# A change to a kernel

A Trainium2 kernel in raw Bass. Each change is traced through the code before it is run; then its result is given, and at the end why.

## The inputs

From the reference program:

~~~python
D_MODEL = 1024
BATCH = 1
SEQ = 256
DEPTH = 2
D_MIX = D_MODEL
POOL_WIDTH = D_MIX // 4
POOL_WINDOWS = (2, 4, 8, 16)
POOL_GROUP = POOL_WIDTH // len(POOL_WINDOWS)
QK_NOPE = 128
QK_ROPE = 64
V_HEAD = 128
ATTN_WIDTH = D_MIX - POOL_WIDTH
N_HEADS = ATTN_WIDTH // V_HEAD
Q_LORA = 384
KV_LORA = 256
IN_WIDTH = POOL_WIDTH + Q_LORA + KV_LORA + QK_ROPE
ROPE_THETA = 10000.0
Q_BLOCK = 128
N_EXPERTS = 64
TOP_K = 8
N_GROUPS = 8
TOPK_GROUPS = 4
D_EXPERT = D_MODEL // 4
ROUTED_SCALE = 2.5
DISPATCH_BLOCK = 256
DEEPNORM_ALPHA = (2.0 * DEPTH) ** 0.25
DEEPNORM_BETA = (8.0 * DEPTH) ** -0.25
LN_EPS = 1e-5
RMS_EPS = 1e-6
kernel_name = "hybrid_pool_mla_moe_deepnorm_adaln"
_drawn_inputs = setup_inputs
def setup_inputs(seed: int = 0) -> dict:
    key = jax.random.key(seed)
    ks = jax.random.split(key, 26)
    L, D, E, F = DEPTH, D_MODEL, N_EXPERTS, D_EXPERT
    def nrm(k, shape, scale):
        return jax.random.normal(k, shape, jnp.float32) * scale
    return {
        "x": nrm(ks[0], (BATCH, SEQ, D), 1.0),
        "c": nrm(ks[1], (BATCH, D), 1.0),
        "positions": (jnp.arange(SEQ, dtype=jnp.int32)[None, :]
                      + jax.random.randint(ks[2], (BATCH, 1), 0, 4096, dtype=jnp.int32)),
        "w_ada": nrm(ks[3], (L, D, 6 * D), D ** -0.5),
        "b_ada": nrm(ks[4], (L, 6 * D), 0.01),
        "w_in": nrm(ks[5], (L, D, IN_WIDTH), D ** -0.5),
        "q_norm_g": 1.0 + nrm(ks[6], (L, Q_LORA), 0.01),
        "kv_norm_g": 1.0 + nrm(ks[7], (L, KV_LORA), 0.01),
        "w_uq": nrm(ks[8], (L, Q_LORA, N_HEADS * (QK_NOPE + QK_ROPE)), Q_LORA ** -0.5),
        "w_ukv": nrm(ks[9], (L, KV_LORA, N_HEADS * (QK_NOPE + V_HEAD)), KV_LORA ** -0.5),
        "w_pool": nrm(ks[10], (L, len(POOL_WINDOWS), POOL_GROUP, POOL_GROUP), POOL_GROUP ** -0.5),
        "pool_scale": 1.0 + nrm(ks[11], (L, POOL_WIDTH), 0.1),
        "w_out": nrm(ks[12], (L, D_MIX, D), DEEPNORM_BETA * D_MIX ** -0.5),
        "ln1_g": 1.0 + nrm(ks[13], (L, D), 0.01),
        "ln1_b": nrm(ks[14], (L, D), 0.01),
        "w_router": nrm(ks[15], (L, D, E), D ** -0.5),
        "router_bias": nrm(ks[16], (L, E), 0.01),
        "w_exp_gate": nrm(ks[17], (L, E, D, F), D ** -0.5),
        "w_exp_up": nrm(ks[18], (L, E, D, F), D ** -0.5),
        "w_exp_down": nrm(ks[19], (L, E, F, D), DEEPNORM_BETA * F ** -0.5),
        "w_sh_gate": nrm(ks[20], (L, D, F), D ** -0.5),
        "w_sh_up": nrm(ks[21], (L, D, F), D ** -0.5),
        "w_sh_down": nrm(ks[22], (L, F, D), DEEPNORM_BETA * F ** -0.5),
        "ln2_g": 1.0 + nrm(ks[23], (L, D), 0.01),
        "ln2_b": nrm(ks[24], (L, D), 0.01),
    }
def setup_inputs(seed=0):
    import zlib
    import numpy as np
    out = dict(_drawn_inputs(seed))
    spreads = {}
    factors = {'q_norm_g': 7.072, 'kv_norm_g': 4.11}
    for name, (base, spread) in spreads.items():
        noise = np.random.default_rng([zlib.crc32(name.encode()), seed]).standard_normal(out[name].shape)
        drawn = base * np.exp(spread * noise) if base else spread * noise
        out[name] = __import__('jax').numpy.asarray(drawn.astype(out[name].dtype))
    for name, factor in factors.items():
        out[name] = (out[name] * factor).astype(out[name].dtype)
    return out
~~~

## The kernel

This version passes the check below. Parts that the changes do not touch are left out, as marked.

~~~python
from contextlib import ExitStack
import numpy as np
import concourse.bass as bass
# ... lines 4 to 9 stand in the diff
AX_X = mybir.AxisListType.X
NT = 2
T = NT * P
D = 1024
KT = D // P
L = 2
# ... lines 16 to 19 left out
H = 6
# ... lines 21 to 23 left out
E, NG, TOPG, TOPK = 64, 8, 4, 8
F = 256
FT = F // P
UNIT = 64
RING = 4
ALPHA = (2.0 * L) ** 0.25
LN_EPS, RMS_EPS = 1e-5, 1e-6
ROUTED = 2.5
SCALE = float(QW) ** -0.5
# ... lines 33 to 54 stand in the diff
    c[:, C_ID:C_ID + P] = np.eye(P)
    causal = np.where(i[:, None] >= i[None, :], 0.0, NEG)
    c[:, C_MASK:C_MASK + P] = causal
    c[:, C_MASK + 2 * P:C_MASK + 3 * P] = causal
    c[:, C_UP:C_UP + P] = i[:, None] < i[None, :]
    c[:, C_ONE:C_ONE + P] = 1.0
# ... lines 61 to 67 stand in the diff
        inside = (t[:, None] <= t[None, :]) & (t[:, None] > t[None, :] - w)
        band[k] = inside / np.minimum(t + 1, w)[None, :] - np.eye(T)
    first = band[:, :P, :].transpose(1, 0, 2).reshape(P, -1)
    second = band[:, P:, P:].transpose(1, 0, 2).reshape(P, -1)
    return c, np.ascontiguousarray(np.concatenate([first, second], axis=1).astype(np.float32))
def decoder_trunk(nc, x, c, positions, w_ada, b_ada, w_in, q_norm_g, kv_norm_g, w_uq, w_ukv, w_pool,
                  pool_scale, w_out, ln1_g, ln1_b, w_router, router_bias, w_exp_gate, w_exp_up,
                  w_exp_down, w_sh_gate, w_sh_up, w_sh_down, ln2_g, ln2_b, consts_dram, band_dram, out):
    mod_dram = nc.dram_tensor("mod_rows", (L, 6 * D), F32, kind="Internal").ap()
    ds = bass.ds
    with ExitStack() as ctx:
        ctx.enter_context(nc.allow_non_contiguous_dma(reason="short vectors laid on partitions"))
        def sb(name, cols, dt=F32, rows=P):
            return ctx.enter_context(nc.sbuf_tensor(name, [rows, cols], dt))
        def sem(name):
# ... lines 83 to 89 stand in the diff
        rows = sb("rows", 5 * D)
        temp = sb("temp", 2 * D)
        const = sb("const", C_N)
        modl = sb("modl", 2 * KT)
        c32 = sb("c32", KT * 32)
# ... lines 95 to 100 stand in the diff
        g_row, lng_row, lnb_row, sc_row, sh_row = (rows[:, i * D:(i + 1) * D] for i in range(5))
# ... lines 102 to 108 stand in the diff
        upper = const[:, C_UP:C_UP + P]
        ones = const[:, C_ONE:C_ONE + P]
        freq = const[:, C_FREQ:C_FREQ + HALF]
        def gate_w(s):
            return ring[:, s * SLOT_W:s * SLOT_W + KT * F].rearrange("p (k f) -> p k f", k=KT)
        def up_w(s):
            return ring[:, s * SLOT_W + KT * F:s * SLOT_W + 2 * KT * F].rearrange("p (k f) -> p k f", k=KT)
        def down_w(s):
            return ring[:, s * SLOT_W + 2 * KT * F:(s + 1) * SLOT_W].rearrange("p (k d) -> p k d", k=FT)
        def gate_up(s):
            return ring[:, s * SLOT_W:s * SLOT_W + 2 * KT * F].rearrange("p (q k f) -> p q k f", q=2, k=KT)
        ada = [ring[:, s * ADA_W:(s + 1) * ADA_W].rearrange("p (g n) -> p g n", g=4) for s in range(ADA_BUFS)]
# ... lines 121 to 133 left out
        latT3 = carve(5 * T).rearrange("p (k t) -> p k t", k=5)
        band_sb = carve(len(WINDOWS) * (T + P))
        band0 = band_sb[:, 0:len(WINDOWS) * T].rearrange("p (g t) -> p g t", t=T)
        band1 = band_sb[:, len(WINDOWS) * T:].rearrange("p (g t) -> p g t", t=P)
        tmT3 = carve(2 * T).rearrange("p (g t) -> p g t", g=2)
        wpool3 = carve(2 * 64).rearrange("p (g d) -> p g d", g=2)
        assert at[0] <= RING * SLOT_W
# ... lines 141 to 145 left out
        sP = temp[:, 0:768].rearrange("p (b n) -> p b n", b=2)
        PT = temp[:, 768:1536].rearrange("p (b n) -> p b n", b=2)
        junk = temp[:, 1536:1536 + QL]
        mt = [0]
        def moe(n):
            mt[0] += n
# ... lines 152 to 172 stand in the diff
        score = rt(0).rearrange("p (j e) -> p j e", j=NT)
        choice = rt(128).rearrange("p (j e) -> p j e", j=NT)
        top2 = rt(256)
        gs = rt(384, NT * NG).rearrange("p (j g) -> p j g", j=NT)
        grank = rt(400, NT * NG).rearrange("p (j g) -> p j g", j=NT)
        cmp1 = rt(512).rearrange("p (j a b) -> p j a b", j=NT, a=NG)
        cmp2 = rt(640).rearrange("p (j a b) -> p j a b", j=NT, a=NG)
        masked = rt(768).rearrange("p (j e) -> p j e", j=NT)
        top8 = rt(896, NT * 8).rearrange("p (j e) -> p j e", j=NT)
        gsum = rt(912, NT)
        grec = rt(914, NT)
        kcnt = temp[0:1, 1024:1024 + E]
# ... lines 185 to 190 stand in the diff
        eps_rms = small[:, 5:6]
        bn = small[:, 16:40].rearrange("p (j s) -> p j s", j=NT)
        mv = small[:, 40:44].rearrange("p (j s) -> p j s", j=NT)
        std = small[:, 44:46]
        rstd = small[:, 46:48]
        nmr = small[:, 48:50]
# ... lines 197 to 203 left out
        cs = sb("cs", NT * ROPE)
# ... lines 205 to 210 left out
        ps = ctx.enter_context(nc.psum_tensor("ps", [P, 8, 512], F32))
        acc3 = ps[:, 0:4, :].rearrange("p (j h) n -> p j h n", j=NT)
        B_F, B_T, B_0, B_1 = 4, 5, 6, 7
        names = """consts_in x_in c_in pos_in eps_set cT_done c32_ready bias_in ada_done mod_val_ready
        modT_done modl_ready mod_written
        rope_ready layer_ready xT_done xT_ready win_in proj_done projA_ready projD_ready ssq_ready std_ready
        lat_ready krp_ready band_in tm_done tm_ready lat_done latT_ready krT_done krT_ready vec_in wpool_in pool_done
        pool_ready w2_in jobs_done jobsA_ready jobsD_ready qr_ready qrT_done qrT_ready scores_done s_ready
# ... lines 219 to 226 stand in the diff
        ada_used = [sem(f"ada_used{i}") for i in range(ADA_BUFS)]
        w_landed = [sem(f"w_landed{i}") for i in range(RING)]
        w_free = [sem(f"w_free{i}") for i in range(RING)]
        def passed(eng):
            eng.sem_inc(s["waits_passed"], 1)
# ... lines 232 to 237 stand in the diff
                eng.sem_inc(s[n], B0)
            for n in twice.split():
                eng.sem_inc(s[n], 2 * B0)
            for one in ones:
                eng.sem_inc(one, 1)
        @block.sync
        def _(sp):
            sp.dma_start(c8, c.rearrange("b (k p) -> (b k) p", p=P)).then_inc(s["c_in"], 16)
            sp.dma_start(const[:, :], consts_dram).then_inc(s["consts_in"], 16)
            sp.dma_start(posi, positions.rearrange("b (j p) -> p (b j)", p=P)).then_inc(s["pos_in"], 16)
            sp.dma_start(x3, x.rearrange("b (j p) d -> p (b j) d", p=P)).then_inc(s["x_in"], 16)
            def ada_tiles(l, first, end):
                for t in range(first, end):
                    part, kt = divmod(t, KT)
                    sp.wait_ge(ada_used[t % ADA_BUFS], l * ADA_USES + t // ADA_BUFS + 1)
                    src = w_ada[ds(l, 1), kt * P:(kt + 1) * P, part * ADA_W:(part + 1) * ADA_W]
                    sp.dma_start(ada[t % ADA_BUFS], src.rearrange("a p (g n) -> p (a g) n", g=4)).then_inc(ada_landed[t % ADA_BUFS], 16)
            def ada_bias(l, part):
                src = b_ada[ds(l, 1), part * ADA_W:(part + 1) * ADA_W]
                for g in range(4):
                    sp.dma_start(mod_bias[part][32 * g:32 * g + 32, :],
                                 src[:, g * 512:(g + 1) * 512].to_broadcast([32, 512])).then_inc(s["bias_in"], 16)
            def store_mod(l, part):
                sp.wait_ge(s["mod_val_ready"], l * 3 + part + 1)
                dst = mod_dram[ds(l, 1), part * ADA_W:(part + 1) * ADA_W].rearrange("a (g n) -> (a g) n", g=4)
                sp.dma_start(dst, mod_val[part][0:P:32, :]).then_inc(s["mod_written"], 16)
                sp.wait_ge(s["mod_written"], (l * 2 + part) * 16)
            def lay(w, l):
                return w[ds(l, 1)]
            def expert(slot, l, e):
                sp.dma_start(gate_w(slot), w_exp_gate[ds(l, 1), ds(e, 1)].rearrange("a b (p k) f -> p (a b k) f", k=KT)).then_inc(w_landed[slot], 16)
                sp.dma_start(up_w(slot), w_exp_up[ds(l, 1), ds(e, 1)].rearrange("a b (p k) f -> p (a b k) f", k=KT)).then_inc(w_landed[slot], 16)
                sp.dma_start(down_w(slot), w_exp_down[ds(l, 1), ds(e, 1)].rearrange("a b (k p) d -> p (a b k) d", p=P)).then_inc(w_landed[slot], 16)
            def row(dst, src, sm_):
                sp.dma_start(dst, src.to_broadcast([P, D])).then_inc(sm_, 16)
            with sp.Fori(0, L) as l:
                def mod_row(dst, m, sm_):
                    row(dst, mod_dram[ds(l, 1), m * D:(m + 1) * D], sm_)
                sp.wait_ge(s["sh_free"], l + 1)
                ada_bias(l, 0)
                for k in range(2):
                    sp.wait_ge(w_free[k], l * (E // RING) + 1)
# ... lines 280 to 291 left out
                for g in range(2):
                    sp.dma_start(wpool3[:, g, :], w_pool[ds(l, 1), 2 * g:2 * g + 2].rearrange("a g c d -> (a g c) d")).then_inc(s["wpool_in"], 16)
                sp.dma_start(uq3, lay(w_uq, l).rearrange("a (k p) n -> p (a k) n", p=P)).then_inc(s["w2_in"], 16)
                sp.dma_start(ukv3, lay(w_ukv, l).rearrange("a (k p) n -> p (a k) n", p=P)).then_inc(s["w2_in"], 16)
# ... lines 296 to 300 left out
                row(lnb_row, lay(ln1_b, l), s["rows1_in"])
                ada_tiles(l, 16, 20)
                store_mod(l, 1)
                mod_row(g_row, 2, s["rows1_in"])
                ada_tiles(l, 20, 24)
# ... lines 306 to 311 stand in the diff
                sp.dma_start(gate_w(3), lay(w_sh_gate, l).rearrange("a (p k) f -> p (a k) f", k=KT)).then_inc(s["sh_landed"], 16)
                sp.dma_start(up_w(3), lay(w_sh_up, l).rearrange("a (p k) f -> p (a k) f", k=KT)).then_inc(s["sh_landed"], 16)
                sp.dma_start(down_w(3), lay(w_sh_down, l).rearrange("a (k p) d -> p (a k) d", p=P)).then_inc(s["sh_landed"], 16)
                expert(2, l, 2)
                sp.wait_ge(s["h2_ready"], (l + 1) * NT)
                sp.dma_start(rbias, lay(router_bias, l).to_broadcast([P, E])).then_inc(s["rbias_in"], 16)
                mod_row(g_row, 5, s["rows2_in"])
                row(lng_row, lay(ln2_g, l), s["rows2_in"])
# ... lines 320 to 329 stand in the diff
        @block.tensor
        def _(pe):
            mm = nc.tensor.matmul
            tr = nc.tensor.transpose
            start_counts(pe, "gu_done midT_done ST_done scat_done", "gath_done down_done",
                         [s["mix_done"], s["sh_free"], *ada_used])
            pe.wait_ge(s["consts_in"], 16)
            pe.wait_ge(s["c_in"], 16)
            tr(ps[:, 4, 0:KT], c8, ident[0:KT, 0:KT]).then_inc(s["cT_done"], 1)
            pe.wait_ge(s["c32_ready"], 1)
            def modulation(l, part):
                for kt in range(KT):
                    t = part * KT + kt
                    pe.wait_ge(ada_landed[t % ADA_BUFS], (l * ADA_USES + t // ADA_BUFS + 1) * 16)
                    passed(pe)
                    for g in range(4):
                        last = mm(ps[32 * g:32 * g + 32, 7, :], c32v[:, kt, :], ada[t % ADA_BUFS][:, g, :],
                                  start=kt == 0, stop=kt == KT - 1)
                    last.then_inc(ada_used[t % ADA_BUFS], 1)
            with pe.Fori(0, L) as l:
# ... lines 350 to 410 left out
                for j in range(NT):
# ... lines 412 to 415 left out
                    last.then_inc(s["jobs_done"], 1)
                n = 2
                for hp in range(H // 2):
# ... lines 419 to 424 left out
                    last.then_inc(s["jobs_done"], 1)
                    n += 1
                for hp in range(H // 2):
# ... lines 428 to 433 left out
                    last.then_inc(s["jobs_done"], 1)
                    n += 1
                for j in range(NT):
                    for hh in range(2):
# ... lines 438 to 441 left out
                        last.then_inc(s["jobs_done"], 1)
# ... lines 443 to 467 left out
                for h in range(H):
# ... lines 469 to 474 left out
                    mm(ps[:, h, P:2 * P], v[1], PT[:, h % 2, 2 * P:3 * P], start=False, stop=True).then_inc(s["pv_done"], 1)
# ... lines 476 to 486 left out
                for kt in range(KT):
                    for j in range(NT):
                        last = tr(ps[:, 4 + kt // 2, (kt % 2) * T + j * P:(kt % 2) * T + (j + 1) * P],
                                  h2p[:, j, kt * P:(kt + 1) * P], ident)
# ... lines 491 to 494 left out
                for j in range(NT):
                    for kt in range(KT):
                        last = mm(ps[:, 4, j * E:(j + 1) * E], xT3[:, kt, j * P:(j + 1) * P], router3[:, kt, :],
                                  start=kt == 0, stop=kt == KT - 1)
                last.then_inc(s["logits_done"], 1)
                pe.wait_ge(s["sh_landed"], (l + 1) * 48)
                for w, b in ((gate_w(3), 5), (up_w(3), 6)):
                    for f in range(FT):
                        for kt in range(KT):
                            last = mm(ps[:, b, f * T:(f + 1) * T], w[:, kt, f * P:(f + 1) * P], xT3[:, kt, :],
                                      start=kt == 0, stop=kt == KT - 1)
                last.then_inc(s["sh_up_done"], 1)
                pe.wait_ge(s["sel_ready"], l + 1)
# ... lines 508 to 515 stand in the diff
                        for half in range(2):
                            last = mm(acc3[:, j, half, :], shmid[:, f, j * P:(j + 1) * P],
                                      down_w(3)[:, f, half * 512:(half + 1) * 512], start=f == 0, stop=f == FT - 1)
                last.then_inc(s["sh_free"], 1)
                def gather(b, half):
                    for kt in range(4 * half, 4 * half + 4):
                        for j in range(NT):
# ... lines 523 to 528 stand in the diff
                b0 = pe.value_load(btab[0:1, 0:1], min_val=B0, max_val=MAXB)
# ... lines 530 to 535 stand in the diff
                        slots = (2 * q, 2 * q + 1)
                        for k in slots:
                            pe.wait_ge(w_landed[k], (l * (E // RING) + i + 1) * 48)
                        passed(pe)
                        with pe.Fori(begin, end) as b:
                            pe.wait_ge(s["hT_ready"], (b + l + 1) * 2)
                            pe.wait_ge(s["y1_ready"], b)
                            passed(pe)
                            for kt in range(KT):
                                for g, k in enumerate(slots):
                                    last = mm(ps[64 * g:64 * g + 64, B_F, :].rearrange("p (q f) -> p q f", q=2),
                                              hTb[:, kt, 64 * g:64 * g + 64], gate_up(k)[:, :, kt, :],
                                              start=kt == 0, stop=kt == KT - 1)
                            last.then_inc(s["gu_done"], 1)
                            pe.wait_ge(s["S_ready"], b + l + 2)
# ... lines 551 to 557 stand in the diff
                            gather(b + 1, 1)
                            def down(half, bank):
                                for f in range(FT):
                                    for g, k in enumerate(slots):
                                        last = mm(ps[64 * g:64 * g + 64, bank, :], midT[:, f, 64 * g:64 * g + 64],
                                                  down_w(k)[:, f, half * 512:(half + 1) * 512], start=f == 0, stop=f == FT - 1)
                                last.then_inc(s["down_done"], 1)
                            pe.wait_ge(s["midT_ready"], b + 1)
# ... lines 566 to 590 stand in the diff
            fn(sinv, ang, ACT.Sin)
            fn(cosv, red, ACT.Sin).then_inc(s["rope_ready"], 1)
            with act.Fori(0, L) as l:
                act.wait_ge(s["modl_ready"], l + 1)
                for kt in range(KT):
                    act.wait_ge(s["xT_done"], l * (KT // 2) + kt // 2 + 1)
                    fn(xT3[:, kt, :], ps[:, 4 + kt // 2, (kt % 2) * T:(kt % 2 + 1) * T], ACT.Identity,
                       scale=modl[:, KT + kt:KT + kt + 1], bias=modl[:, kt:kt + 1]).then_inc(s["xT_ready"], 1)
                act.wait_ge(s["proj_done"], l + 1)
                fn(proj3[:, 0, :].rearrange("p (b n) -> p b n", b=2), ps[:, 0:2, 0:HW], ACT.Copy).then_inc(s["projA_ready"], 1)
                act.wait_ge(s["projA_ready"], l + 1)
                act.wait_ge(s["projD_ready"], l + 1)
                for j in range(NT):
                    fn(junk, proj3[:, j, POOL:POOL + QL], ACT.Square, accum_out=ssq[:, j, 0:1]).then_inc(s["ssq_ready"], 1)
                    act.wait_ge(s["ssq_ready"], l * 4 + 2 * j + 1)
                    fn(junk[:, 0:KVL], proj3[:, j, POOL + QL:POOL + QL + KVL], ACT.Square, accum_out=ssq[:, j, 1:2]).then_inc(s["ssq_ready"], 1)
                    act.wait_ge(s["ssq_ready"], l * 4 + 2 * j + 2)
                fn(rms[:, :, 0], ssq[:, :, 0], ACT.Sqrt, scale=1.0 / QL, bias=eps_rms)
                fn(rms[:, :, 1], ssq[:, :, 1], ACT.Sqrt, scale=1.0 / KVL, bias=eps_rms).then_inc(s["std_ready"], 1)
# ... lines 610 to 615 left out
                fn(krT3, ps[:, 0, :].rearrange("p (v t) -> p v t", v=2), ACT.Copy).then_inc(s["krT_ready"], 1)
                for n in range(2, 12):
                    act.wait_ge(s["jobs_done"], l * 12 + n + 1)
# ... lines 619 to 626 left out
                    fn(dst, src, ACT.Copy).then_inc(s["jobsA_ready"], 1)
                act.wait_ge(s["qrT_done"], l + 1)
                fn(qrT3.rearrange("p h t -> p (h t)"), ps[:, 0:2, :].rearrange("p b n -> p (b n)")[:, 0:3 * T], ACT.Copy).then_inc(s["qrT_ready"], 1)
# ... lines 630 to 634 left out
                def mixed(h):
                    act.wait_ge(s["pv_done"], l * H + h + 1)
                    fn(xT3[:, 2 + h, :], ps[:, h, 0:T], ACT.Copy).then_inc(s["pv_ready"], 1)
                exps(0)
                for h in range(H):
# ... lines 640 to 644 left out
                    fn(PT[:, h % 2, :], ps[:, 6 + h % 2, 0:3 * P], ACT.Copy).then_inc(s["PT_ready"], 1)
# ... lines 646 to 648 left out
                def norm(which):
                    act.wait_ge(s["ln_stats"], 2 * l + which + 1)
                    fn(std, mv[:, :, 1], ACT.Sqrt, bias=eps_ln).then_inc(s["ln_std"], 1)
                    act.wait_ge(s["ln_coef"], 2 * l + which + 1)
                    for j in range(NT):
                        fn(t3[:, j, :], t3[:, j, :], ACT.Identity, scale=rstd[:, j:j + 1], bias=nmr[:, j:j + 1]).then_inc(s["ln_norm"], 1)
                norm(0)
                for b in range(4):
                    act.wait_ge(s["h2T_done"], l * 4 + b + 1)
                    fn(xT3[:, 2 * b:2 * b + 2, :], ps[:, 4 + b, :].rearrange("p (k t) -> p k t", k=2), ACT.Copy).then_inc(s["h2T_ready"], 1)
                act.wait_ge(s["logits_done"], l + 1)
                fn(score.rearrange("p j e -> p (j e)"), ps[:, 4, 0:NT * E], ACT.Exp, scale=-1.0).then_inc(s["esc_ready"], 1)
                act.wait_ge(s["sh_up_done"], l + 1)
                fn(shsil, ps[:, 5, :], ACT.Silu).then_inc(s["shsil_ready"], 1)
                def gathered(b, half):
                    act.wait_ge(s["gath_done"], (b + l) * 2 + half + 1)
                    fn(hTb[:, 4 * half:4 * half + 4, :], ps[:, B_0 + half, :].rearrange("p (k n) -> p k n", k=4), ACT.Copy).then_inc(s["hT_ready"], 1)
                act.wait_ge(s["table_ready"], l + 1)
                passed(act)
                b0 = act.value_load(btab[0:1, 0:1], min_val=B0, max_val=MAXB)
                gathered(b0, 0)
                gathered(b0, 1)
                with act.Fori(0, E // 2) as r:
                    begin, end = blocks(act, r)
                    with act.Fori(begin, end) as b:
                        act.wait_ge(s["gu_done"], b + 1)
                        act.wait_ge(s["mid_ready"], b)
# ... lines 676 to 689 stand in the diff
            pool.wait_ge(s["consts_in"], 16)
            with pool.Fori(0, L) as l:
                def one_hot(count):
                    eng.tensor_tensor(S, iota, Rc.unsqueeze(3).to_broadcast([P, NT, 2, UNIT]), ALU.subtract).then_inc(s["dist_ready"], 1)
                    pool.wait_ge(s["dist_ready"], count)
                    passed(pool)
                    return eng.tensor_scalar(S, S, 0.0, None, ALU.is_equal)
                pool.wait_ge(s["table_ready"], l + 1)
# ... lines 698 to 727 stand in the diff
                dve.wait_ge(s["pro_link"], links[0])
            plink(v.memset(ubase, float(B0)))
            dve.wait_ge(s["pos_in"], 16)
            dve.wait_ge(s["consts_in"], 16)
            plink(v.tensor_copy(posf, posi))
            for j in range(NT):
                ins = v.tensor_scalar(ang[:, j, :], freq, posf[:, j:j + 1], None, ALU.mult)
            plink(ins)
            def reduce_angle(dst, quarter):
                plink(v.tensor_scalar(turns, ang, 0.15915494309189535, 0.25 * quarter, ALU.mult, ALU.add))
                plink(v.tensor_scalar(turns, turns, MAGIC, None, ALU.add))
                plink(v.tensor_scalar(turns, turns, -MAGIC, None, ALU.add))
                src = ang
                for part in TWO_PI_PARTS:
                    plink(v.scalar_tensor_tensor(dst, turns, -part, src, ALU.mult, ALU.add))
                    src = dst
                if quarter:
                    plink(v.tensor_scalar(dst, dst, 1.5707963267948966, None, ALU.add))
                return v.tensor_scalar(dst, dst, 3.1415925, -3.1415925, ALU.min, ALU.max)
            plink(reduce_angle(red, 1))
            reduce_angle(ang, 0).then_inc(s["ang_ready"], 1)
# ... lines 749 to 752 left out
            with dve.Fori(0, L) as l:
                def link(ins, own=False):
                    links[1] += 1
                    ins.then_inc(s["dve_link"], 1)
                    dve.wait_ge(s["dve_link"], l * DVE_LINKS + links[1])
                    if own:
                        passed(dve)
                def mod_value(part, plus_one):
                    dve.wait_ge(ada_used[(part * KT + KT - 1) % ADA_BUFS], l * ADA_USES + (part * KT + KT - 1) // ADA_BUFS + 2)
                    dve.wait_ge(s["bias_in"], (l * 3 + part + 1) * 64)
# ... lines 763 to 768 left out
                mod_value(0, slice(64, 128)).then_inc(s["mod_val_ready"], 1)
# ... lines 770 to 799 left out
                for j in range(NT):
                    dve.wait_ge(s["jobs_done"], l * 12 + j + 1)
# ... lines 802 to 810 left out
                    v.tensor_tensor(rtmp[:, j], q1, si, ALU.mult).then_inc(s["jobsD_ready"], 1)
                    dve.wait_ge(s["jobsD_ready"], l * NT + j + 1)
                    v.tensor_tensor(o2, o2, rtmp[:, j], ALU.add).then_inc(s["qr_ready"], 1)
                dve.wait_ge(s["qrT_done"], l + 1)
                def scores(h):
# ... lines 816 to 821 left out
                    v.tensor_scalar(nmx[:, h, :], mx[:, h, :], -SCALE, None, ALU.mult).then_inc(s["s_ready"], 1)
                scores(0)
                for h in range(H):
# ... lines 825 to 829 left out
                    v.tensor_scalar(sP[:, h % 2, P:3 * P], sP[:, h % 2, P:3 * P], rsm[:, h, 1:2], None, ALU.mult).then_inc(s["probs_ready"], 1)
                def norm(which):
# ... lines 832 to 840 left out
                    v.scalar_tensor_tensor(nmr, mv[:, :, 0], -1.0, rstd, ALU.mult, ALU.mult).then_inc(s["ln_coef"], 1)
                    for j in range(NT):
# ... lines 843 to 845 left out
                        if which == 0:
# ... lines 847 to 849 left out
                            v.tensor_tensor(hv, hv, sh_row.rearrange("p (q k) -> p q k", k=KT), ALU.add).then_inc(s["h2_ready"], 1)
                mod_value(2, slice(0, 64)).then_inc(s["mod_val_ready"], 1)
# ... lines 852 to 878 left out
                keep = grank.rearrange("p j g -> p (j g)").unsqueeze(2).to_broadcast([P, NT * NG, 8])
                drop = gs.rearrange("p j g -> p (j g)").unsqueeze(2).to_broadcast([P, NT * NG, 8])
                link(v.tensor_tensor(m4, ch, keep, ALU.mult))
                link(v.tensor_tensor(m4, m4, drop, ALU.add), own=True)
# ... lines 883 to 885 left out
                for j in range(NT):
                    ins = v.match_replace(sel[:, j, :], top8[:, j, :], masked[:, j, :], -3e38)
                link(ins)
                v.tensor_tensor(sel, sel, masked, ALU.not_equal).then_inc(s["sel_ready"], 1)
                dve.wait_ge(s["sel_ready"], l + 1)
                link(v.tensor_tensor(G, sel, score, ALU.mult))
                link(v.tensor_reduce(gsum, G, AX_X, ALU.add))
                link(v.reciprocal(grec, gsum))
                for j in range(NT):
                    v.tensor_scalar(G[:, j, :], G[:, j, :], grec[:, j:j + 1], ROUTED, ALU.mult, ALU.mult)
                dve.wait_ge(s["shsil_ready"], l + 1)
# ... lines 897 to 905 stand in the diff
                    link(v.tensor_tensor(kcnt, kcnt, kcnt2, ALU.add))
                link(v.tensor_reduce(kmax, kcnt.rearrange("p (r g) -> p r g", g=2), AX_X, ALU.max))
                link(v.tensor_tensor_scan(kcum[:, 0:E // 2], ones[0:1, 0:E // 2], kmax, ubase, ALU.mult, ALU.add))
                v.tensor_copy(btab[0:1, 1:E // 2 + 1], kcum[:, 0:E // 2])
                link(v.tensor_copy(btab[0:1, 0:1], ubase))
# ... lines 911 to 931 stand in the diff
                dve.wait_ge(s["scat_done"], total)
                dve.wait_ge(s["hT_ready"], (total + l + 1) * 2)
                dve.wait_ge(s["rows2_in"], (l + 1) * 48)
                norm(1)
                link(v.tensor_copy(std, rstd))
            assert links[1] == DVE_LINKS, links
# ... lines 938 to 955 left out
~~~

## The check

Each version is built for the chip and then run in the instruction-level simulator with its race detector on. The run must end, and the outputs must be finite and agree with the reference within bounds. A version can fail by a data race, a semaphore race, a deadlock, NaN or inf, wrong values, a read of memory that it has not written, or a refusal by the build. The simulator fills memory that was never written with NaN and refuses most reads of bytes that still belong to an earlier tile.

## Change 1, to the kernel above

~~~diff
--- before.py
+++ after.py
@@ -4,6 +4,7 @@
 from concourse import mybir
 P = 128
 F32 = mybir.dt.float32
+F32R = mybir.dt.float32r
 I32 = mybir.dt.int32
 ALU = mybir.AluOpType
 ACT = mybir.ActivationFunctionType
@@ -33,22 +34,26 @@
 NEG = -1e30
 ADA_W = 2048
 ADA_PARTS = 6 * D // ADA_W
-ADA_BUFS = 6
+ADA_BUFS = 4
 ADA_USES = ADA_PARTS * KT // ADA_BUFS
 TWO_PI_PARTS = (6.28125, 0.0019350051879882812, 3.0199159819567396e-07)
 MAGIC = 12582912.0
 SLOT_W = 3 * KT * F
-DVE_LINKS = 81
+DVE_LINKS = 83
 B0 = 1
 MAXB = B0 + L * (E // 2) * (T // UNIT)
 C_ID = 0
-C_MASK = C_ID + P
+C_GATE = C_ID + P
+C_MASK = C_GATE + NT * 2
 C_UP = C_MASK + 3 * P
 C_ONE = C_UP + P
 C_IOTA = C_ONE + P
 C_FREQ = C_IOTA + UNIT
 C_LT = C_FREQ + HALF
-C_N = C_LT + NG * NG
+C_KEY = C_LT + NG * NG
+C_KEYC = C_KEY + E
+C_NUM = C_KEYC + 1
+C_N = C_NUM + 1
 def shape_constants():
     c = np.zeros((P, C_N), np.float32)
     i = np.arange(P)
@@ -61,7 +66,12 @@
     c[:, C_IOTA:C_IOTA + UNIT] = np.arange(UNIT)[None, :]
     c[:, C_FREQ:C_FREQ + HALF] = (10000.0 ** (-np.arange(HALF) / HALF)).astype(np.float32)[None, :]
     g = np.arange(NG)
-    c[:, C_LT:] = (g[None, :] < g[:, None]).astype(np.float32).reshape(1, -1)
+    e = np.arange(P)
+    key = (E - 1 - e) + np.where(e < RING, (RING - e) * 2.0 ** 20, 0.0)
+    c[:, C_KEY:C_KEY + E] = key[None, :E]
+    c[:, C_KEYC] = key
+    c[:, C_NUM] = e
+    c[:, C_LT:C_LT + NG * NG] = (g[None, :] < g[:, None]).astype(np.float32).reshape(1, -1)
     t = np.arange(T)
     band = np.zeros((len(WINDOWS), T, T), np.float32)
     for k, w in enumerate(WINDOWS):
@@ -83,7 +93,8 @@
             return ctx.enter_context(nc.semaphore(name))
         ring = sb("ring", RING * SLOT_W)
         w1 = sb("w1", KT * D)
-        w2 = sb("w2", 6912)
+        w2 = sb("w2", 4560)
+        scat = ctx.enter_context(nc.sbuf_tensor("scat", [P, T + 2 * D], F32R))
         router_sb = sb("router_sb", KT * E)
         x_sb = sb("x_sb", NT * D)
         xT = sb("xT", KT * T)
@@ -95,6 +106,7 @@
         small = sb("small", 160)
         colv = sb("colv", 8)
         btab = sb("btab", E // 2 + 1, I32, 1)
+        otab = sb("otab", E, I32, 1)
         x3 = x_sb[:, :].rearrange("p (j d) -> p j d", j=NT)
         xT3 = xT[:, :].rearrange("p (k t) -> p k t", k=KT)
         t3 = temp[:, :].rearrange("p (j d) -> p j d", j=NT)
@@ -102,7 +114,7 @@
         win3 = w1[:, 0:KT * INW].rearrange("p (k n) -> p k n", k=KT)
         wout3 = w1[:, :].rearrange("p (k n) -> p k n", k=KT)
         uq3 = w2[:, 0:3 * H * QW].rearrange("p (k n) -> p k n", k=3)
-        ukv3 = w2[:, 3456:3456 + 2 * H * 256].rearrange("p (k n) -> p k n", k=2)
+        ukv3 = ring[:, ADA_BUFS * ADA_W:ADA_BUFS * ADA_W + 2 * H * 256].rearrange("p (k n) -> p k n", k=2)
         router3 = router_sb[:, :].rearrange("p (k e) -> p k e", k=KT)
         ident = const[:, C_ID:C_ID + P]
         mask = const[:, C_MASK:C_MASK + 3 * P]
@@ -152,21 +164,23 @@
             return w2[:, mt[0] - n:mt[0]]
         h2p = moe(NT * D).rearrange("p (j d) -> p j d", j=NT)
         hTb = moe(KT * P).rearrange("p (k n) -> p k n", k=KT)
-        ysb = moe(D)
-        ST = moe(T)
+        ST = scat[:, 0:T]
+        y_hi, y_lo = scat[:, T:T + D], scat[:, T + D:]
         S = moe(NT * P).rearrange("p (j g n) -> p j g n", j=NT, g=2)
-        SG = moe(NT * P).rearrange("p (j g n) -> p j g n", j=NT, g=2)
         sil = moe(F)
         mid = moe(F)
         midT = moe(FT * P).rearrange("p (k n) -> p k n", k=FT)
         R = moe(NT * E).rearrange("p (j e) -> p j e", j=NT)
         G = moe(NT * E).rearrange("p (j e) -> p j e", j=NT)
         Rc = moe(NT * 2).rearrange("p (j g) -> p j g", j=NT)
-        Gc = moe(NT * 2).rearrange("p (j g) -> p j g", j=NT)
+        Gc = const[:, C_GATE:C_GATE + NT * 2].rearrange("p (j g) -> p j g", j=NT)
+        TW = P + NT * 2
+        ident_gates = const[:, C_ID:C_ID + TW]
+        gslot = moe(1)
         sel = moe(NT * E).rearrange("p (j e) -> p j e", j=NT)
-        shmid = moe(FT * T).rearrange("p (k t) -> p k t", k=FT)
+        shmid = hTb[:, 0:4, :].rearrange("p k n -> p (k n)").rearrange("p (k t) -> p k t", k=FT)
         rbias = moe(E)
-        assert mt[0] <= 6912
+        assert mt[0] <= 4560
         shsil = temp[:, 1536:2048]
         def rt(i, n=NT * E):
             return temp[:, i:i + n]
@@ -185,6 +199,10 @@
         kcum = temp[0:1, 1088:1088 + E]
         kcnt2 = temp[0:1, 1160:1160 + E]
         kmax = temp[0:1, 1224:1224 + E // 2]
+        key = rt(1260, E)
+        above = rt(1324, E)
+        place = rt(1388, E)
+        ecol = rt(1452, 3)
         posi = small[:, 0:2].bitcast(I32)
         posf = small[:, 2:4]
         eps_ln = small[:, 4:5]
@@ -219,8 +237,8 @@
         exp_ready probs_ready pT_done PT_ready pv_done pv_ready wout_in mix_done rows1_in rows2_in ln_stats
         ln_std ln_coef ln_norm h2_ready h2T_done h2T_ready router_in rbias_in logits_done esc_ready sh_up_done
         shsil_ready shmid_ready sel_ready rank_done table_ready rg_ready
-        sh_landed S_ready gath_done hT_ready gu_done sil_ready mid_ready SG_ready midT_done midT_ready down_done
-        ST_done ST_ready y0_ready y1_ready scat_done sh_free out_done ang_ready gc_ready rc_ready pro_link
+        sh_landed S_ready gath_done hT_ready gu_done sil_ready mid_ready midT_done midT_ready down_done
+        ST_done ST_ready y0_ready y1_ready scat_done sh_free out_done ang_ready hi_ready y_free count_ready key_ready place_ready order_done gc_ready rc_ready pro_link
         dve_link waits_passed dist_ready""".split()
         s = {n: sem(n) for n in names}
         ada_landed = [sem(f"ada_landed{i}") for i in range(ADA_BUFS)]
@@ -232,6 +250,8 @@
         def blocks(eng, r):
             begin = eng.value_load(btab[0:1, ds(r, 1)], min_val=B0, max_val=MAXB)
             return begin, eng.value_load(btab[0:1, ds(r + 1, 1)], min_val=B0, max_val=MAXB)
+        def placed(eng, place):
+            return eng.value_load(otab[0:1, ds(place, 1)], min_val=0, max_val=E - 1)
         block = ctx.enter_context(nc.Block())
         def start_counts(eng, counts="", twice="", ones=()):
             for n in counts.split():
@@ -306,6 +326,7 @@
                 store_mod(l, 2)
                 mod_row(sc_row, 4, s["rows1_in"])
                 mod_row(sh_row, 3, s["rows1_in"])
+                sp.wait_ge(s["jobs_done"], (l + 1) * 12)
                 for k in range(2):
                     expert(k, l, k)
                 sp.wait_ge(s["pv_ready"], (l + 1) * H)
@@ -320,10 +341,13 @@
                 row(lnb_row, lay(ln2_b, l), s["rows2_in"])
                 sp.wait_ge(s["sh_free"], l + 2)
                 expert(3, l, 3)
+                sp.wait_ge(s["table_ready"], l + 1)
+                passed(sp)
                 with sp.Fori(1, E // RING) as i:
                     for k in range(RING):
+                        e = placed(sp, i * RING + k)
                         sp.wait_ge(w_free[k], l * (E // RING) + i + 1)
-                        expert(k, l, i * RING + k)
+                        expert(k, l, e)
             sp.wait_ge(s["layer_ready"], L + 1)
             sp.dma_start(out.rearrange("b (j p) d -> p (b j) d", p=P), x3).then_inc(s["out_done"], 16)
             sp.wait_ge(s["out_done"], 16)
@@ -508,8 +532,11 @@
                 mm(ps[:, 7, 0:E], upper, sel[:, 0, :], start=True, stop=True)
                 mm(ps[:, 7, E:2 * E], ones, sel[:, 0, :], start=True, stop=False)
                 mm(ps[:, 7, E:2 * E], upper, sel[:, 1, :], start=False, stop=True)
-                mm(ps[0:1, 7, 2 * E:3 * E], ones[:, 0:1], sel[:, 0, :], start=True, stop=False)
-                mm(ps[0:1, 7, 2 * E:3 * E], ones[:, 0:1], sel[:, 1, :], start=False, stop=True).then_inc(s["rank_done"], 1)
+                for j in range(NT):
+                    mm(ps[0:E, 7, 2 * E:3 * E], ones[:, 0:E], sel[:, j, :], start=j == 0, stop=j == 1)
+                for j in range(NT):
+                    last = mm(ps[0:E, 7, 3 * E:3 * E + 1], sel[:, j, :], ones[:, 0:1], start=j == 0, stop=j == 1)
+                last.then_inc(s["rank_done"], 1)
                 pe.wait_ge(s["shmid_ready"], l + 1)
                 for f in range(FT):
                     for j in range(NT):
@@ -523,6 +550,15 @@
                             last = mm(ps[:, B_0 + half, (kt % 4) * P:(kt % 4 + 1) * P], h2p[:, j, kt * P:(kt + 1) * P],
                                       S[:, j].rearrange("p g n -> p (g n)"), start=j == 0, stop=j == NT - 1)
                     last.then_inc(s["gath_done"], 1)
+                pe.wait_ge(s["place_ready"], l + 1)
+                passed(pe)
+                mm(ps[0:1, 7, 4 * E:5 * E], ecol[0:E, 2:3], place[0:E, :], start=True, stop=True)
+                mm(ps[0:1, 7, 5 * E:6 * E], const[0:E, C_NUM:C_NUM + 1], place[0:E, :], start=True, stop=True).then_inc(s["order_done"], 1)
+                def turned(b):
+                    for j in range(NT):
+                        last = mm(ps[:, B_T, j * TW:(j + 1) * TW], S[:, j].rearrange("p g n -> p (g n)"),
+                                  ident_gates, start=True, stop=True)
+                    last.then_inc(s["ST_done"], 1)
                 pe.wait_ge(s["table_ready"], l + 1)
                 pe.wait_ge(s["shmid_ready"], l + 1)
                 passed(pe)
@@ -530,6 +566,7 @@
                 pe.wait_ge(s["S_ready"], b0 + l + 1)
                 gather(b0, 0)
                 gather(b0, 1)
+                turned(b0)
                 with pe.Fori(0, E // RING) as i:
                     for q in range(2):
                         begin, end = blocks(pe, i * 2 + q)
@@ -551,7 +588,7 @@
                             pe.wait_ge(s["y0_ready"], b)
                             gather(b + 1, 0)
                             pe.wait_ge(s["mid_ready"], b + 1)
-                            pe.wait_ge(s["ST_ready"], b)
+                            pe.wait_ge(s["ST_ready"], b + l + 1)
                             for f in range(FT):
                                 last = tr(ps[:, B_T, f * P:(f + 1) * P], mid[:, f * P:(f + 1) * P], ident)
                             last.then_inc(s["midT_done"], 1)
@@ -566,25 +603,22 @@
                             pe.wait_ge(s["hT_ready"], (b + l + 1) * 2 + 1)
                             passed(pe)
                             down(0, B_0)
-                            pe.wait_ge(s["SG_ready"], b + 1)
-                            for j in range(NT):
-                                last = tr(ps[:, B_T, j * P:(j + 1) * P], SG[:, j].rearrange("p g n -> p (g n)"), ident)
-                            last.then_inc(s["ST_done"], 1)
+                            turned(b + 1)
                             down(1, B_F)
-                            pe.wait_ge(s["ST_ready"], b + 1)
                             for half in range(2):
                                 pe.wait_ge(s[f"y{half}_ready"], b + 1)
                                 for j in range(NT):
-                                    last = mm(acc3[:, j, half, :], ST[:, j * P:(j + 1) * P],
-                                              ysb[:, half * 512:(half + 1) * 512], start=False, stop=True,
-                                              skip_group_check=True)
+                                    for part in (y_hi, y_lo):
+                                        last = mm(acc3[:, j, half, :], ST[:, j * P:(j + 1) * P],
+                                                  part[:, half * 512:(half + 1) * 512], start=False, stop=True,
+                                                  skip_group_check=True)
                             last.then_inc(s["scat_done"], 1)
                 last = pe.value_load(btab[0:1, E // 2:E // 2 + 1], min_val=B0, max_val=MAXB)
                 pe.wait_ge(s["hT_ready"], (last + l + 1) * 2)
         @block.scalar
         def _(act):
             fn = nc.scalar.activation
-            start_counts(act, "sil_ready y0_ready", "hT_ready")
+            start_counts(act, "sil_ready", "hT_ready")
             act.wait_ge(s["cT_done"], 1)
             fn(c32v, ps[:, 4, 0:KT].unsqueeze(2).to_broadcast([P, KT, 32]), ACT.Silu).then_inc(s["c32_ready"], 1)
             act.wait_ge(s["ang_ready"], 1)
@@ -676,14 +710,11 @@
                         fn(sil, ps[:, B_F, 0:F], ACT.Silu).then_inc(s["sil_ready"], 1)
                         gathered(b + 1, 0)
                         gathered(b + 1, 1)
-                        act.wait_ge(s["down_done"], b * 2 + 1)
-                        act.wait_ge(s["scat_done"], b)
-                        fn(ysb[:, 0:512], ps[:, B_0, :], ACT.Copy).then_inc(s["y0_ready"], 1)
                 norm(1)
         @block.gpsimd
         def _(pool):
             eng = nc.gpsimd
-            start_counts(pool, "S_ready SG_ready rc_ready dist_ready")
+            start_counts(pool, "S_ready rc_ready dist_ready")
             eng.memset(eps_ln, LN_EPS)
             eng.memset(eps_rms, RMS_EPS).then_inc(s["eps_set"], 1)
             iota = const[:, C_IOTA:C_IOTA + UNIT].unsqueeze(1).unsqueeze(1).to_broadcast([P, NT, 2, UNIT])
@@ -698,30 +729,28 @@
                 passed(pool)
                 with pool.Fori(0, E // 2) as r:
                     begin, end = blocks(pool, r)
-                    pool.wait_ge(s["SG_ready"], begin)
+                    pool.wait_ge(s["ST_done"], begin + l)
                     pool.wait_ge(s["rc_ready"], l * (E // 2) + r + begin)
                     passed(pool)
-                    eng.tensor_copy(Gc, G[:, :, ds(r * 2, 2)]).then_inc(s["gc_ready"], 1)
-                    eng.tensor_copy(Rc, R[:, :, ds(r * 2, 2)]).then_inc(s["rc_ready"], 1)
-                    pool.wait_ge(s["gc_ready"], l * (E // 2) + r + 1)
-                    passed(pool)
+                    for g in range(2):
+                        e = placed(pool, r * 2 + g)
+                        eng.tensor_copy(Gc[:, :, g:g + 1], G[:, :, ds(e, 1)])
+                        last = eng.tensor_copy(Rc[:, :, g:g + 1], R[:, :, ds(e, 1)])
+                    last.then_inc(s["rc_ready"], 1)
                     with pool.Fori(begin, end) as b:
                         pool.wait_ge(s["rc_ready"], l * (E // 2) + r + 1 + b)
-                        pool.wait_ge(s["gath_done"], (b + l) * 2)
+                        pool.wait_ge(s["ST_done"], b + l)
                         one_hot(b + l + 1).then_inc(s["S_ready"], 1)
-                        pool.wait_ge(s["S_ready"], b + l + 1)
-                        pool.wait_ge(s["ST_done"], b)
-                        eng.tensor_tensor(SG, S, Gc.unsqueeze(3).to_broadcast([P, NT, 2, UNIT]), ALU.mult).then_inc(s["SG_ready"], 1)
                         eng.tensor_scalar(Rc, Rc, -float(UNIT), None, ALU.add).then_inc(s["rc_ready"], 1)
                 last = pool.value_load(btab[0:1, E // 2:E // 2 + 1], min_val=B0, max_val=MAXB)
                 pool.wait_ge(s["rc_ready"], (l + 1) * (E // 2) + last)
-                pool.wait_ge(s["gath_done"], (last + l) * 2)
+                pool.wait_ge(s["ST_done"], last + l)
                 one_hot(last + l + 1).then_inc(s["S_ready"], 1)
         @block.vector
         def _(dve):
             v = nc.vector
             links = [0, 0]
-            start_counts(dve, "mid_ready midT_ready ST_ready y1_ready", ones=w_free)
+            start_counts(dve, "mid_ready midT_ready ST_ready y0_ready y1_ready", "hi_ready", ones=w_free)
             def plink(ins):
                 links[0] += 1
                 ins.then_inc(s["pro_link"], 1)
@@ -897,9 +926,17 @@
                 v.tensor_tensor(shmid.rearrange("p k t -> p (k t)"), shsil, ps[:, 6, :], ALU.mult).then_inc(s["shmid_ready"], 1)
                 dve.wait_ge(s["rank_done"], l + 1)
                 rk = ps[:, 7, 0:NT * E].rearrange("p (j e) -> p j e", j=NT)
-                cnt = ps[0:1, 7, NT * E:NT * E + E]
-                link(v.scalar_tensor_tensor(R, rk, 1024.0, sel, ALU.add, ALU.mult))
+                v.scalar_tensor_tensor(R, rk, 1024.0, sel, ALU.add, ALU.mult)
+                v.tensor_copy(ecol[0:E, 2:3], ps[0:E, 7, 3 * E:3 * E + 1])
+                v.scalar_tensor_tensor(ecol[0:E, 0:1], ps[0:E, 7, 3 * E:3 * E + 1], float(E), const[0:E, C_KEYC:C_KEYC + 1], ALU.mult, ALU.add)
+                link(v.scalar_tensor_tensor(key[0:E, :], ps[0:E, 7, 2 * E:3 * E], float(E), const[0:E, C_KEY:C_KEY + E], ALU.mult, ALU.add))
+                link(v.tensor_scalar(above[0:E, :], key[0:E, :], ecol[0:E, 0:1], None, ALU.is_gt))
+                link(v.tensor_reduce(ecol[0:E, 1:2], above[0:E, :], AX_X, ALU.add))
+                v.tensor_scalar(place[0:E, :], const[0:E, C_IOTA:C_IOTA + E], ecol[0:E, 1:2], None, ALU.is_equal).then_inc(s["place_ready"], 1)
                 v.tensor_scalar(R, R, -1024.0, None, ALU.add)
+                dve.wait_ge(s["order_done"], l + 1)
+                cnt = ps[0:1, 7, 4 * E:5 * E]
+                v.tensor_copy(otab[0:1, :], ps[0:1, 7, 5 * E:6 * E])
                 link(v.tensor_scalar(kcnt, cnt, UNIT + 0.5, 1.0, ALU.is_gt, ALU.add))
                 for k in range(2, T // UNIT):
                     link(v.tensor_scalar(kcnt2, cnt, k * UNIT + 0.5, None, ALU.is_gt))
@@ -911,21 +948,39 @@
                 v.tensor_copy(ubase, kcum[:, E // 2 - 1:E // 2]).then_inc(s["table_ready"], 1)
                 dve.wait_ge(s["table_ready"], l + 1)
                 passed(dve)
+                b0 = dve.value_load(btab[0:1, 0:1], min_val=B0, max_val=MAXB)
+                def turned(b):
+                    dve.wait_ge(s["ST_done"], b + l + 1)
+                    passed(dve)
+                    for g in range(2):
+                        q = slice(g * UNIT, (g + 1) * UNIT)
+                        v.tensor_scalar(gslot[q, :], ps[q, B_T, P + g:P + g + 1],
+                                        ps[q, B_T, TW + P + 2 + g:TW + P + 3 + g], None, ALU.add)
+                    return v.tensor_copy(ST.rearrange("p (j n) -> p j n", j=NT),
+                                         ps[:, B_T, 0:NT * TW].rearrange("p (j n) -> p j n", j=NT)[:, :, 0:P])
+                def parts(b, half, bank):
+                    hi, lo = (y[:, half * 512:(half + 1) * 512] for y in (y_hi, y_lo))
+                    dve.wait_ge(s["down_done"], b * 2 + half + 1)
+                    v.tensor_copy(hi, ps[:, bank, :]).then_inc(s["hi_ready"], 1)
+                    dve.wait_ge(s["hi_ready"], b * 2 + half + 1)
+                    return v.tensor_tensor(lo, ps[:, bank, :], hi.bitcast(F32), ALU.subtract)
+                turned(b0).then_inc(s["ST_ready"], 1)
                 with dve.Fori(0, E // RING) as i:
                     for q in range(2):
                         begin, end = blocks(dve, i * 2 + q)
                         with dve.Fori(begin, end) as b:
                             dve.wait_ge(s["sil_ready"], b + 1)
                             dve.wait_ge(s["midT_done"], b)
-                            v.tensor_tensor(mid, sil, ps[:, B_F, F:2 * F], ALU.mult).then_inc(s["mid_ready"], 1)
+                            dve.wait_ge(s["ST_ready"], b + l + 1)
+                            passed(dve)
+                            v.scalar_tensor_tensor(mid, ps[:, B_F, F:2 * F], gslot, sil, ALU.mult, ALU.mult).then_inc(s["mid_ready"], 1)
                             dve.wait_ge(s["midT_done"], b + 1)
                             dve.wait_ge(s["down_done"], b * 2)
                             v.tensor_copy(midT.rearrange("p k n -> p (k n)"), ps[:, B_T, 0:FT * P]).then_inc(s["midT_ready"], 1)
-                            dve.wait_ge(s["ST_done"], b + 1)
-                            dve.wait_ge(s["scat_done"], b)
-                            v.tensor_copy(ST, ps[:, B_T, 0:T]).then_inc(s["ST_ready"], 1)
-                            dve.wait_ge(s["down_done"], b * 2 + 2)
-                            v.tensor_copy(ysb[:, 512:D], ps[:, B_F, :]).then_inc(s["y1_ready"], 1)
+                            parts(b, 0, B_0).then_inc(s["y0_ready"], 1)
+                            parts(b, 1, B_F).then_inc(s["y1_ready"], 1)
+                            dve.wait_ge(s["scat_done"], b + 1)
+                            turned(b + 1).then_inc(s["ST_ready"], 1)
                         for k in (2 * q, 2 * q + 1):
                             dve.sem_inc(w_free[k], 1)
                 total = dve.value_load(btab[0:1, E // 2:E // 2 + 1], min_val=B0, max_val=MAXB)
~~~

### Trace

1. The diff in order.
   - Constants: `F32R`; `ADA_BUFS` 6 to 4; `DVE_LINKS` 81 to 83; new const columns GATE, KEY, KEYC and NUM.
   - Buffers: `w2` is 4560, `scat` is new in F32R, `otab` is new, `ukv3` moves into `ring`, `shmid` lies in `hTb`, `Gc` in `const`, and key/above/place/ecol in `temp`.
   - Semaphores: `SG_ready` goes, `hi_ready`, `place_ready` and `order_done` arrive, and `y0_ready` moves to DVE.
   - SP: a wait on `jobs_done`, and experts fetched through `otab`.
   - PE: counts and order matmuls in bank 7, `turned` in bank 5, scatter from two parts.
   - ACT loses the y0 copy. Pool loses SG and loads experts by place. DVE sorts, takes the gate from PSUM and splits y.

2. Sizes. `moe` adds 2048+1024+256+256+256+256+128+128+4+1+128+64 = 4549, within 4560. `uq3` needs 3*6*192 = 3456. The visible SBUF tensors sum to 24576+8192+4560+2304+512+2048+2048+5120+2048+998+16+256+160+8+33+64+128 = 53071 words, or 212284 bytes. The Trainium skill (SBUF) gives about 208 KiB usable, so about 500 bytes remain. The change adds 344 net. Allocations in left-out lines cannot be added, so a small risk stays.

3. Ada ring. `ADA_USES` = 24/4 = 6. Tile 7 uses buffer 3 for the second time. PE starts each count at 1, so its use gives 3, and `mod_value(0)` waits l*6+1+2 = 3. Layer 1 adds 6. Tiles 16 to 19 now wait for uses of 12 to 15, all of part 1, which `store_mod(l, 1)` requires directly afterwards anyway. Tiles 20 to 23 wait for 16 to 19; the old code also needed 16 and 17. The order of earlier tiles against other loads is partly left out.

4. Does `ukv3` collide? It covers ring 8192 to 11264, inside slot 1, past the four ada buffers. Its load follows the `w_free[k]` waits for slots 0 and 1. Expert 1 overwrites it only after `sp.wait_ge(s["jobs_done"], (l + 1) * 12)`, and the jobs number 2+3+3+4 = 12. The start of `carve` is left out and decides whether anything else lies there; slots 0 and 1 formerly held exactly the ada buffers.

5. Sort. The key is count*64 + 63 - e, plus (4-e)*2^20 for e below 4. Its maximum is about 4.2 million, exact below 2^24. Experts 0 to 3 take places 0 to 3, matching the slots preloaded before the table. `above` on row e' counts larger keys, so `place` is a permutation. The two matmuls give counts and expert numbers by place. SP fetches place 4i+k into slot k; Pool's pair r = 2i+q reads places 2r and 2r+1, which are slots 2q and 2q+1. `kcnt` is in the same order.

6. Bank 7. The groups at 0:E, E:2E, 2E:3E and 3E are issued one after another. The skill's PSUM page says a start clears bits, not data, so finished groups keep their values. Could the order matmuls collide with DVE reads? They wait for `place_ready`, after the linked key read; DVE next reads the bank after `order_done`. `gather(b0, 1)` follows `table_ready`, after both reads. Columns end at 384 of 512.

7. Links. One link on R goes, and key, above and reduce add three: 81+2 = 83. `ecol` column 0 is written before the linked key instruction in the strict FIFO. R's second pass follows those links.

8. `shmid` is `hTb[:, 0:4]`, 512 columns as required. ACT overwrites it only after `gath_done`; PE matmuls complete in program order, so the shared ones have finished reading. Layer 1 writes it after DVE waited `hT_ready` at (total+l+1)*2.

9. `turned`. lhsT is S, rhs is 132 columns, and two outputs take 264 columns of bank 5. Token-half 0 gates sit at P+g, half 1 at TW+P+2+g, as DVE reads them. Is a PSUM pointer beside a PSUM tensor legal? The skill's PSUM page says pointer scalars do not count toward the one-input limit. The first use of bank 5 by `turned` in a layer follows `shmid_ready`, which followed ACT's silu read.

10. ST counts. Both start at 1. Layer 0, b0=1: `turned(1)` makes `ST_done` 2 and then `ST_ready` 2, matching b+l+1. With n blocks in layer 0 there are n+1 turns; layer 1's first makes each n+3, and b0=n+1 with l=1 asks n+3. In trip b PE waits `ST_ready` b+l+1 before the mid transposes, and `midT_ready` b+1 before `turned(b + 1)`, so both reads of bank 5 are over. DVE overwrites ST after `scat_done` b+1; the mid instruction has already read `gslot`.

11. Pool. Gc and Rc are rewritten after `ST_done` >= begin+l, reached by `turned(begin-1)`, itself after its gathers. `rc_ready`: 1 at start, 2 after the copies, wait 0+0+1+1 = 2; after one block 3, and r=1 with begin 2 waits 3. Does Gc's lack of an increment matter? Each core runs its share in order and Rc's completion counts all eight, so the later wait covers Gc. PE in block b needs `S_ready` b+l+2; that one-hot needs only `turned(b)`, from the block before. The last trip's extra one-hot needs `turned(last-1)`. No cycle forms.

12. y parts. `down_done` and `hi_ready` start at 2. At b=1, half 0 waits 3 on each and half 1 waits 4. `y0_ready` starts at 1 on DVE; `gather(b+1,0)` waits b, the release of bank 6 by the former block. Overwriting y_hi and y_lo follows the former `scat_done`. `down(1)` may write bank 4 once mid has been read. PE then needs y0 and y1, which need only down results. The removed ACT copy took its `down_done` and `scat_done` waits with it, and both now stand on DVE.

13. F32R. ST, y_hi and y_lo are declared F32R, and both matmul operands match. ST is one-hot, and the lo part restores what hi drops. The subtraction has one PSUM tensor input and hi bitcast to F32. The Trainium skill does not say which builder checks apply to this dtype.

14. Gates. `mid` is up*gate*silu per slot, and an empty slot has gate 0. This equals scaling in the scatter.

15. `otab` is written before `table_ready`; SP and Pool wait for that before loading. Its rewrite in layer 1 comes after SP's loads fed DMAs PE consumed, and after Pool's one-hots.

16. Weighing. No fault is established. The riskiest new access is Pool's Gc rewrite inside the operand of `turned`, closed by `pool.wait_ge(s["ST_done"], begin + l)`. The hidden carve start, the narrow SBUF margin and F32R checks leave doubt. The forecast is a pass.

Verdict before the run: it passes the check (chance of passing: 79 in 100).

### Result

The version passed the check.

## Why change 1 passed

A near version failed with a data race:

~~~text
PsumBankConflict: PSUM bank conflict (core 0): PE WRITE(ps) and the earlier DVE READ(ps) both use PSUM bank 7, partitions 0-31, and nothing orders them: the earlier instruction is DVE instruction #165 and engine PE is only synchronized with DVE instructions through #164.
[cut]
~~~

From that version to this one:

~~~diff
--- before.py
+++ after.py
@@ -40,5 +40,5 @@
 MAGIC = 12582912.0
 SLOT_W = 3 * KT * F
-DVE_LINKS = 84
+DVE_LINKS = 83
 B0 = 1
 MAXB = B0 + L * (E // 2) * (T // UNIT)
@@ -927,4 +927,5 @@
                 dve.wait_ge(s["rank_done"], l + 1)
                 rk = ps[:, 7, 0:NT * E].rearrange("p (j e) -> p j e", j=NT)
+                v.scalar_tensor_tensor(R, rk, 1024.0, sel, ALU.add, ALU.mult)
                 v.tensor_copy(ecol[0:E, 2:3], ps[0:E, 7, 3 * E:3 * E + 1])
                 v.scalar_tensor_tensor(ecol[0:E, 0:1], ps[0:E, 7, 3 * E:3 * E + 1], float(E), const[0:E, C_KEYC:C_KEYC + 1], ALU.mult, ALU.add)
@@ -933,5 +934,4 @@
                 link(v.tensor_reduce(ecol[0:E, 1:2], above[0:E, :], AX_X, ALU.add))
                 v.tensor_scalar(place[0:E, :], const[0:E, C_IOTA:C_IOTA + E], ecol[0:E, 1:2], None, ALU.is_equal).then_inc(s["place_ready"], 1)
-                link(v.scalar_tensor_tensor(R, rk, 1024.0, sel, ALU.add, ALU.mult))
                 v.tensor_scalar(R, R, -1024.0, None, ALU.add)
                 dve.wait_ge(s["order_done"], l + 1)
~~~

The easiest place to break was bank 7 between the rank results and the order matmuls. PE writes `ps[0:1, 7, 4 * E:5 * E]` and `ps[0:1, 7, 5 * E:6 * E]` after `pe.wait_ge(s["place_ready"], l + 1)`. That wait covers only DVE instructions up to the one writing `place`. In this version `v.scalar_tensor_tensor(R, rk, 1024.0, sel, ALU.add, ALU.mult)` stands right after `rk` is formed, before the `ecol` and `key` reads and the increment. VectorE is strict FIFO, so `place_ready` implies that all those bank reads are over. The next DVE reads of the bank wait for `order_done`.

The near version issued the R read as a `link` after the increment. Its message says PE writes bank 7 while synchronized only through DVE instruction #164, and #165 reads it; #165 is likely that R read and #164 likely the `place` instruction. The link ordered DVE with itself, not PE. Moving the read and dropping its link also explains 84 to 83.

The columns are disjoint, yet the rule, given by the message and by the Trainium skill on PSUM, goes by bank and 32-partition quadrant. On a chip the overlap can raise `PSUM_COLLISION` and corrupt the read (not run).

The trace in hindsight. The forecast was right. Step 6 decided the case: the order matmuls wait for `place_ready`, and DVE next reads bank 7 after `order_done`. It names the linked key read but not the earlier R read, which the strict FIFO covers. Step 7's 81 + 2 = 83 recounts. Step 16 ranked the Gc rewrite as riskiest, while the near version broke in bank 7. Step 2's sum recounts to 212284 bytes, with about 500 left. The pass settles its doubt about left-out allocations, step 4's about the hidden carve start, and step 13's about the builder's F32R checks. Those three rested partly on unprinted lines or rules.

To carry over. When a change lets PE write new columns of a PSUM bank that DVE still reads, list every DVE read of that bank and quadrant and check that each is ordered against PE's write, for example issued before the increment PE waits for, with that increment on a DVE compute instruction or a drain, or issued after DVE has waited for PE's own completion. A DVE self-link after that increment does not hold PE back.
